# Two-layer transformer encoder with memory attention and squared-ReLU MLP

A Trainium2 kernel in Tile, and a series of changes to it. Each change is traced through the code, then its result is given.

The kernel runs a list of weight chunks, `plan`: each 2048-column chunk is loaded into a `raw` tile, split by ScalarE and VectorE into `hi` and `lo` halves, and multiplied on TensorE with activations that are split the same way. "S" work accumulates a 128-row transposed block over all `KT` values of `k` in one PSUM tile of `ps_acc`; "M" work accumulates one 512-column block in two such tiles, one per token tile, over four chunks. Each finished block calls its `done` function, which evacuates PSUM into SBUF (for the first four memory-key blocks through `later`), and follow-up steps such as attention, transposes and norms are queued with `later` and released by `tick`, which the main loop calls once per half chunk. The last two chunks of the last down block run token tile by token tile, so that `finish` can normalise and store each tile as soon as its sum is complete. Dependencies between engines are tracked on the tiles, and the tile framework generates the semaphore waits and the slot reuse.

## The inputs

The reference program's inputs, by name, type and shape:

~~~text
x: float32 [1, 256, 2048]
mem: float32 [1, 256, 2048]
mem_norm: float32 [2048]
attn_norm: float32 [2, 2048]
mlp_norm: float32 [2, 2048]
a_w_in: float32 [1, 2048, 5120]
a_rpb: float32 [1, 12, 15, 31]
b_w_in: float32 [1, 2048, 3072]
b_q_norm: float32 [1, 128]
b_k_norm: float32 [1, 128]
w_mem_kv: float32 [2, 2048, 1024]
w_o: float32 [2, 2048, 2048]
w_up: float32 [2, 2048, 8192]
w_down: float32 [2, 8192, 2048]
final_norm: float32 [2048]
~~~

## The kernel

This version passes the check below.

~~~python
import math
from contextlib import ExitStack
import numpy as np
import concourse.bass as bass
import concourse.tile as tile
from concourse import mybir
from concourse._compat import with_exitstack
F32 = mybir.dt.float32
F32R = mybir.dt.float32r
AF = mybir.ActivationFunctionType
ALU = mybir.AluOpType
AX = mybir.AxisListType
P = 128
D = 2048
SEQ = 256
NT = SEQ // P
KT = D // P
DFF = 8192
HD = 128
NH = 12
NKV = 4
NMH = 4
GRID_W = 64
WIN_H, WIN_W = 8, 16
ROWS = SEQ // GRID_W
THETA = 10000.0
EPS = 1e-6
SCALE = HD**-0.5
CH = 2048
HALF = CH // 2
PARTS = 4
MASKED = -1e30
C_COS = 0
C_SIN = C_COS + NT * HD
C_QN = C_SIN + NT * HD
C_KN = C_QN + HD
C_END = C_KN + HD
XW = KT * SEQ
G_MEM, G_A0, G_A1, G_M0, G_M1 = range(5)
BJ = ROWS + 2
class Work:
    def __init__(self, kind, src, acts, first, begins, last, start, done):
        self.kind, self.src, self.acts = kind, src, acts
        self.first, self.begins, self.last, self.start, self.done = first, begins, last, start, done
@with_exitstack
def encoder_kernel(ctx: ExitStack, tc: tile.TileContext, t: dict, out: bass.AP):
    nc = tc.nc
    const = ctx.enter_context(tc.tile_pool(name="const", bufs=1))
    wpool = ctx.enter_context(tc.tile_pool(name="wpool", bufs=1))
    big = ctx.enter_context(tc.tile_pool(name="big", bufs=2))
    keep = ctx.enter_context(tc.tile_pool(name="keep", bufs=1))
    work = ctx.enter_context(tc.tile_pool(name="work", bufs=2))
    small = ctx.enter_context(tc.tile_pool(name="small", bufs=3))
    ps_acc = ctx.enter_context(tc.tile_pool(name="ps_acc", bufs=4, space=bass.MemoryType.PSUM))
    ps_att = ctx.enter_context(tc.tile_pool(name="ps_att", bufs=4, space=bass.MemoryType.PSUM))
    gains = const.tile([P, 5 * KT], F32, name="gains")
    nc.sync.dma_start(gains, t["gains"])
    h = keep.tile([P, NT, D], F32, name="h")
    mem0 = h.rearrange("p a b -> p (a b)")
    raws = [wpool.tile([P, CH], F32, tag="raw", bufs=3, name=f"raw{c}") for c in range(2)]
    for j in range(8):
        s = slice(j * 512, (j + 1) * 512)
        nc.sync.dma_start(mem0[:, s], t["memT"][:, s])
        if j % 2 == 0:
            s = slice(j * 256, (j + 2) * 256)
            for c in range(2):
                nc.sync.dma_start(raws[c][:, s], t["w_km0"][c][:, s])
    ident = const.tile([P, P], F32, name="ident")
    ones = work.tile([P, P], F32, tag="pT", name="ones")
    nc.gpsimd.memset(ones, 1.0)
    mhalf = const.tile([P, 8], F32, name="mhalf")
    nc.gpsimd.memset(mhalf, -0.5)
    warm = const.tile([P, 1], F32, name="warm")
    nc.scalar.activation(warm, mhalf[:, :1], AF.Exp)
    def gain(which, k):
        return gains[:, which * KT + k : which * KT + k + 1]
    box: dict = {}
    plan: list[Work] = []
    halves = []
    state = {"prep": 0, "tick": 0}
    pending: list = []
    LOOK = 3
    def new_half(i):
        hi = wpool.tile([P, HALF], F32R, tag="hi", bufs=4, name=f"hi{i}")
        lo = wpool.tile([P, HALF], F32R, tag="lo", bufs=4, name=f"lo{i}")
        halves.append((hi, lo))
        return hi, lo
    def prep_to(n):
        while state["prep"] < min(n, 2 * len(plan)):
            i = state["prep"]
            c, hf = divmod(i, 2)
            if hf == 0:
                raw = wpool.tile([P, CH], F32, tag="raw", bufs=3, name=f"raw{c}")
                nc.sync.dma_start(raw, plan[c].src)
                state["raw"] = raw
            split(*new_half(i), state["raw"][:, hf * HALF : (hf + 1) * HALF])
            state["prep"] += 1
    pin = tc.keep_in_program_order
    def later(n, fn, *args):
        pending.append((state["tick"] + n, fn, args))
    def tick():
        state["tick"] += 1
        while True:
            due = [x for x in pending if x[0] <= state["tick"]]
            if not due:
                return
            pending.remove(due[0])
            due[0][1](*due[0][2])
    def m_products(w, hf, i, hi, lo, keep_order=False):
        acts = w.acts()
        for j in range(2):
            k = w.first + hf * 2 + j
            s = slice(j * 512, (j + 1) * 512)
            ah = acts[:, k, i * P : (i + 1) * P]
            al = acts[:, k, SEQ + i * P : SEQ + (i + 1) * P]
            st, sp = w.begins and hf == 0 and j == 0, w.last and hf == 1 and j == 1
            first = nc.tensor.matmul(w.ps[i], ah, hi[:, s], start=st, stop=False)
            if keep_order:
                pin(first)
            nc.tensor.matmul(w.ps[i], ah, lo[:, s], start=False, stop=False)
            nc.tensor.matmul(w.ps[i], al, hi[:, s], start=False, stop=sp)
    def s_products(w, k0, nk, hi, lo):
        acts, ps = w.acts(), w.ps
        for j in range(nk):
            k = k0 + j
            s = slice(j * P, (j + 1) * P)
            nc.tensor.matmul(ps, hi[:, s], acts[:, k, :], start=k == 0, stop=False)
            nc.tensor.matmul(ps[:, SEQ:], lo[:, s], acts[:, k, :SEQ], start=False, stop=k == KT - 1)
    def begin():
        box["memT"] = big.tile([P, KT, 512], F32R, tag="big", name="memT0")
        tiles = {}
        for w in plan[:2]:
            w.start(w)
        for q in range(4):
            for k in range(4 * q, 4 * q + 4):
                split_pair(box["memT"], mem0[:, k * SEQ : (k + 1) * SEQ], G_MEM, k)
                if k % 4 == 0:
                    for c, w in enumerate(plan[:2]):
                        if q % 2 == 0:
                            tiles[c] = new_half(2 * c + q // 2)
                        s = slice(q % 2 * 512, q % 2 * 512 + 512)
                        split(*(x[:, s] for x in tiles[c]), raws[c][:, q * 512 : (q + 1) * 512])
            for c, w in enumerate(plan[:2]):
                s = slice(q % 2 * 512, q % 2 * 512 + 512)
                s_products(w, 4 * q, 4, *(x[:, s] for x in tiles[c]))
        halves[:] = [None] * 4
        state["prep"] = 4
        for w in plan[:2]:
            w.done(w)
        for i in range(4):
            tick()
            prep_to(min(5 + i, 4 + LOOK))
    def run_plan():
        begin()
        n = 4
        for w in plan[2:-2]:
            w.start(w)
            for hf in range(2):
                prep_to(n + LOOK)
                hi, lo = halves[n]
                halves[n] = None
                if w.kind == "S":
                    s_products(w, hf * (KT // 2), KT // 2, hi, lo)
                else:
                    for i in range(NT):
                        m_products(w, hf, i, hi, lo)
                n += 1
                if hf == 1 and w.last:
                    w.done(w)
                tick()
        for i in range(NT):
            for c, w in enumerate(plan[-2:]):
                w.start(w)
                for hf in range(2):
                    m = n + 2 * c + hf
                    prep_to(m + LOOK)
                    m_products(w, hf, i, *halves[m], keep_order=True)
            plan[-1].done(plan[-1], i)
            tick()
    def add_s(src, acts, done):
        def start(w):
            w.ps = ps_acc.tile([P, 512], F32, tag="acc", name="ps_s")
        plan.append(Work("S", src, acts, 0, True, True, start, done))
    def add_m(srcs, acts, done):
        add_ms([(srcs, done)], acts, [(0, c) for c in range(len(srcs))])
    def add_ms(blocks, acts, order):
        ps = {}
        for n, (b, c) in enumerate(order):
            begins = all(o[0] != b for o in order[:n])
            def start(w, b=b, begins=begins):
                if begins:
                    ps[b] = [ps_acc.tile([P, 512], F32, tag="acc", name="ps_m") for _ in range(NT)]
                w.ps = ps[b]
            last = all(o[0] != b for o in order[n + 1 :])
            plan.append(Work("M", blocks[b][0][c], acts, c * 4, begins, last, start, blocks[b][1]))
    def split(dst_hi, dst_lo, src):
        nc.scalar.activation(dst_hi, src, AF.Copy)
        nc.vector.tensor_tensor(dst_lo, src, dst_hi.bitcast(F32), op=ALU.subtract)
    def rstd_of(ss, n, name):
        w = ss.shape[-1]
        v = small.tile([P, w], F32, tag="rs_v", name=f"{name}_v")
        nc.vector.tensor_scalar(v, ss, 1.0 / n, EPS, op0=ALU.mult, op1=ALU.add)
        r = small.tile([P, w], F32, tag="rs_r", name=f"{name}_r")
        nc.gpsimd.tensor_tensor(r, v, mhalf[:, :w], op=ALU.pow)
        return r
    def transposed(dst, srcs, ks, which):
        for a in range(0, len(ks), 2):
            pt = ps_att.tile([P, 2, SEQ], F32, tag="att", name="pt_n")
            for b, k in enumerate(ks[a : a + 2]):
                for i in range(NT):
                    nc.tensor.transpose(pt[:, b, i * P : (i + 1) * P], srcs[i][:, k * P : (k + 1) * P], ident)
            for b, k in enumerate(ks[a : a + 2]):
                split_pair(dst, pt[:, b, :], which, k)
    def split_pair(dst, src, which, k):
        g = gain(which, k)
        nc.scalar.activation(dst[:, k, :SEQ], src, AF.Copy, scale=g)
        nc.vector.scalar_tensor_tensor(dst[:, k, SEQ:], src, g, dst[:, k, :SEQ].bitcast(F32),
                                       op0=ALU.mult, op1=ALU.subtract)
    def along_free(r, res):
        dg = work.tile([P, NT, P], F32, tag="sc", bufs=3, name="diag")
        for i in range(NT):
            nc.vector.tensor_scalar(dg[:, i, :], ident, r[:, i : i + 1], None, op0=ALU.mult)
        pt = ps_att.tile([P, 512], F32, tag="att", name="pt_r")
        nc.tensor.matmul(pt[:, :SEQ], ones, dg.rearrange("p a b -> p (a b)"), start=True, stop=True)
        nc.vector.tensor_copy(res, pt[:, :SEQ])
    def summed(ps, name, row=None, factor=1.0):
        a = work.tile([P, SEQ], F32, tag="sum_a", name=f"{name}_a")
        nc.scalar.activation(a, ps[:, SEQ:], AF.Copy)
        s = work.tile([P, SEQ], F32, tag="sum_s", name=f"{name}_s")
        nc.vector.tensor_tensor(s, ps[:, :SEQ], a, op=ALU.add)
        if row is not None:
            nc.vector.scalar_tensor_tensor(s, s, factor, row, op0=ALU.mult, op1=ALU.mult)
        return s
    def attend(qT, kT, bias=None):
        sc_ps = ps_att.tile([P, NT, SEQ], F32, tag="att", name="sc_ps")
        for s in range(NT):
            i = NT - 1 - s
            qh, ql = qT[:, i * P : (i + 1) * P], qT[:, SEQ + i * P : SEQ + (i + 1) * P]
            nc.tensor.matmul(sc_ps[:, s, :], qh, kT[:, :SEQ], start=True, stop=False)
            nc.tensor.matmul(sc_ps[:, s, :], qh, kT[:, SEQ:], start=False, stop=False)
            nc.tensor.matmul(sc_ps[:, s, :], ql, kT[:, :SEQ], start=False, stop=True)
        sc = work.tile([P, NT, SEQ], F32, tag="sc", bufs=3, name="sc")
        nm = small.tile([P, NT], F32, tag="nm", name="nm")
        sm = small.tile([P, NT], F32, tag="sm", name="sm")
        if bias is not None:
            over = bass.AP(tensor=bias.tensor, offset=bias.offset,
                           ap=[bias.ap[0], [2 * GRID_W, NT], [1, SEQ]])
            nc.vector.tensor_tensor(sc, sc_ps, over, op=ALU.add)
        src = sc_ps if bias is None else sc
        nc.vector.tensor_reduce(nm, src, axis=AX.X, op=ALU.max, negate=True)
        for s in range(NT):
            nc.scalar.activation(sc[:, s, :], src[:, s, :], AF.Exp, bias=nm[:, s : s + 1],
                                 accum_out=sm[:, s : s + 1])
        rs = small.tile([P, NT], F32, tag="rs", name="rs")
        nc.vector.reciprocal(rs, sm)
        for s in range(NT):
            nc.vector.tensor_scalar(sc[:, s, :], sc[:, s, :], rs[:, s : s + 1], None, op0=ALU.mult)
        return sc
    def attend2(sc):
        pt = ps_att.tile([P, NT, SEQ], F32, tag="att", name="pt_a")
        for s in range(NT):
            i = NT - 1 - s
            for k in range(NT):
                nc.tensor.transpose(pt[:, k, i * P : (i + 1) * P], sc[:, s, k * P : (k + 1) * P], ident)
        pT = work.tile([P, 2, NT, SEQ], F32R, tag="pT", name="pT")
        split(pT[:, 0], pT[:, 1], pt)
        return pT
    def attend3(pT, v, head, cat):
        av = ps_att.tile([P, 512], F32, tag="att", name="av")
        for k in range(NT):
            nc.tensor.matmul(av[:, :SEQ], v(0, k), pT[:, 0, k, :], start=k == 0, stop=False)
            nc.tensor.matmul(av[:, :SEQ], v(0, k), pT[:, 1, k, :], start=False, stop=False)
            nc.tensor.matmul(av[:, :SEQ], v(1, k), pT[:, 0, k, :], start=False, stop=k == NT - 1)
        split(cat[:, head, :SEQ], cat[:, head, SEQ:], av[:, :SEQ])
    def attention(jobs, at, gap=1, lag=1):
        def step(n, job, prev):
            qT, kT, bias, v, head, cat = job
            if n == 0:
                res = attend(qT, kT, bias)
            elif n == 1:
                res = attend2(prev)
            else:
                return attend3(prev, v, head, cat)
            results[n, head] = res
        results = {}
        for t in range(len(jobs) + 2):
            for n in range(3):
                if 0 <= t - n < len(jobs):
                    j = t - n
                    later(at + gap * j + lag * n,
                          lambda n=n, job=jobs[j]: step(n, job, results.get((n - 1, job[4]))))
    ssq = [keep.tile([P, NT, 4], F32, name=f"ssq{i}") for i in range(4)]
    def get(name):
        return lambda: box[name]
    def keys(name):
        return keep.tile([P, NMH, 512], F32R, tag="keys", name=name)
    def values(pool, tag, name):
        return pool.tile([P, 2, NT, 512], F32R, tag=tag, name=name)
    def head_of(v, hd):
        return lambda part, kt: v[:, part, kt, hd * HD : (hd + 1) * HD]
    def put_values(v, ps, scale):
        for i in range(NT):
            r = scale[:, i : i + 1]
            nc.scalar.activation(v[:, 0, i, :], ps[i], AF.Copy, scale=r)
            nc.vector.scalar_tensor_tensor(v[:, 1, i, :], ps[i], r, v[:, 0, i, :].bitcast(F32),
                                           op0=ALU.mult, op1=ALU.subtract)
    def km_done(layer, hd):
        def f(w):
            if layer == 0:
                later((5, 5, 1, 1)[hd], put, w)
            else:
                put(w)
        def put(w):
            if hd == 0:
                box["km"] = keys("km")
            s = summed(w.ps, "km", box["mem_row"])
            split(box["km"][:, hd, :SEQ], box["km"][:, hd, SEQ:], s)
        return f
    def vm_done(w):
        box["vm"] = values(keep, "values", "vm")
        put_values(box["vm"], w.ps, box["mem_col"])
    def add_mem(layer):
        for hd in range(NMH):
            add_s(t[f"w_km{layer}"][hd], get("memT"), km_done(layer, hd))
        add_m([t[f"w_vm{layer}"][c] for c in range(4)], get("memT"), vm_done)
    mem_sq = work.tile([P, 512], F32, tag="b_o", bufs=3, name="mem_sq")
    def mem_squares(j):
        m = mem0[:, j * 512 : (j + 1) * 512]
        if j == 0:
            pin(nc.scalar.activation(mem_sq, m, AF.Square))
        else:
            y = work.tile([P, 512], F32, tag="b_y", name="mem_y")
            pin(nc.scalar.activation(y, m, AF.Square))
            nc.vector.tensor_tensor(mem_sq, mem_sq, y, op=ALU.add)
    def mem_stats():
        pt = ps_att.tile([P, 512], F32, tag="att", name="pt_m")
        for i in range(NT):
            for b in range(2):
                nc.tensor.matmul(pt[:, i : i + 1], mem_sq[:, b * SEQ + i * P : b * SEQ + (i + 1) * P], ones[:, :1],
                                 start=b == 0, stop=b == 1)
        box["mem_col"] = keep.tile([P, NT], F32, name="mem_col")
        nc.vector.tensor_copy(box["mem_col"], rstd_of(pt[:, :NT], D, "mem"))
        box["mem_row"] = keep.tile([P, SEQ], F32, name="mem_row")
        along_free(box["mem_col"], box["mem_row"])
    def mem_again(j):
        if j == 0:
            box["memT"] = big.tile([P, KT, 512], F32R, tag="big", name="memT1")
        m = work.tile([P, 2, SEQ], F32, tag="sc", bufs=3, name="mem_p")
        nc.sync.dma_start(m, t["memT"][:, j * 512 : (j + 1) * 512].rearrange("p (a b) -> p a b", a=2))
        for b in range(2):
            split_pair(box["memT"], m[:, b, :], G_MEM, 2 * j + b)
    def x_load():
        for i in range(NT):
            pin(nc.sync.dma_start(h[:, i, :], t["x"][i * P : (i + 1) * P, :]))
        box["xT"] = []
        for a in range(2):
            y = work.tile([P, 8, SEQ], F32, tag="l4", name="xT")
            pin(nc.sync.dma_start(y.rearrange("p a b -> p (a b)"), t["xT"][:, a * XW // 2 : (a + 1) * XW // 2]))
            box["xT"].append(y)
    def x_stats():
        ss = small.tile([P, NT], F32, tag="ss0", name="x_ss")
        for i in range(NT):
            for b in range(4):
                sq = work.tile([P, 512], F32, tag="b_y2", name="sq")
                nc.scalar.activation(sq, h[:, i, b * 512 : (b + 1) * 512], AF.Square, accum_out=ssq[0][:, i, b : b + 1])
        nc.vector.tensor_reduce(ss, ssq[0], axis=AX.X, op=ALU.add)
        box["x_col"] = keep.tile([P, NT], F32, name="x_col")
        nc.vector.tensor_copy(box["x_col"], rstd_of(ss, D, "x"))
        box["x_row"] = keep.tile([P, SEQ], F32, name="x_row")
        along_free(box["x_col"], box["x_row"])
    def x_norm(j):
        if j == 0:
            box["nT"] = big.tile([P, KT, 512], F32R, tag="big", name="nT0")
        for k in (2 * j, 2 * j + 1):
            split_pair(box["nT"], box["xT"][k // 8][:, k % 8, :], G_A0, k)
    add_mem(0)
    GH = 4
    def a_v_done(g):
        def f(w):
            box["v", g] = values(work, "l4", "va")
            put_values(box["v", g], w.ps, box["x_col"])
        return f
    def a_q_done(hd):
        def f(w):
            q = work.tile([P, 512], F32R, tag="b_y", name="qT")
            s = summed(w.ps, "q", box["x_row"], SCALE)
            split(q[:, :SEQ], q[:, SEQ:], s)
            box["q", hd] = q
        return f
    def a_k_done(hd):
        def f(w):
            k = work.tile([P, 512], F32R, tag="b_y2", name="kT")
            s = summed(w.ps, "k", box["x_row"])
            split(k[:, :SEQ], k[:, SEQ:], s)
            b = work.tile([P, BJ * GRID_W], F32, tag="b_o", bufs=3, name="bias")
            nc.sync.dma_start(b, t["bias"][hd])
            attention([(box.pop(("q", hd)), k, b, head_of(box["v", hd // GH], hd % GH), hd, box["cat"])], 1)
        return f
    def a_qm_done(hd):
        def f(w):
            if hd == 0:
                box["cat"] = big.tile([P, KT, 512], F32R, tag="big", name="cat0")
            q = work.tile([P, 512], F32R, tag="b_y", name="qmT")
            s = summed(w.ps, "qm", box["x_row"], SCALE)
            split(q[:, :SEQ], q[:, SEQ:], s)
            attention([(q, box["km"][:, hd, :], None, head_of(box["vm"], hd), NH + hd, box["cat"])], 1)
        return f
    for hd in range(NMH):
        add_s(t["w_aqm"][hd], get("nT"), a_qm_done(hd))
    for g in range(NH // GH):
        add_m([t["w_av"][g * 4 + c] for c in range(4)], get("nT"), a_v_done(g))
        for hd in range(g * GH, (g + 1) * GH):
            add_s(t["w_aq"][hd], get("nT"), a_q_done(hd))
            add_s(t["w_ak"][hd], get("nT"), a_k_done(hd))
    def sum_squares(which, i, nb):
        sq = work.tile([P, 512], F32, tag="b_y2", name="sq")
        nc.scalar.activation(sq, h[:, i, nb * 512 : (nb + 1) * 512], AF.Square,
                             accum_out=ssq[which][:, i, nb : nb + 1])
    def total(which):
        s = small.tile([P, NT], F32, tag="ss0", name="ss_t")
        nc.vector.tensor_reduce(s, ssq[which], axis=AX.X, op=ALU.add)
        return s
    def o_done(layer, nb):
        def f(w):
            which = 2 * layer
            for i in range(NT):
                hs = h[:, i, nb * 512 : (nb + 1) * 512]
                nc.vector.tensor_tensor(hs, w.ps[i], hs, op=ALU.add)
                sum_squares(which, i, nb)
            if nb == 0:
                box["hT"] = big.tile([P, KT, 512], F32R, tag="big", name=f"hT{layer}")
            later(1, transposed, box["hT"], [h[:, i, :] for i in range(NT)],
                  list(range(nb * 4, nb * 4 + 4)), (G_M0, G_M1)[layer])
            if nb == 3:
                def inv():
                    v = small.tile([P, NT], F32, tag="rs_v", name="mlp_v")
                    nc.vector.tensor_scalar(v, total(which), 1.0 / D, EPS, op0=ALU.mult, op1=ALU.add)
                    box["inv"] = keep.tile([P, NT], F32, tag="inv", name="inv")
                    nc.vector.reciprocal(box["inv"], v)
                later(2, inv)
        return f
    def up_done(layer, part, m):
        def f(w):
            if m == 0 and part == 0:
                box["h1"] = big.tile([P, KT, 512], F32R, tag="big", name=f"h1_{layer}")
            h1 = box["h1"]
            s = summed(w.ps, "up")
            r = work.tile([P, SEQ], F32, tag="pT", name="relu2")
            nc.vector.scalar_tensor_tensor(r, s, 0.0, s, op0=ALU.max, op1=ALU.mult)
            split(h1[:, m, :SEQ], h1[:, m, SEQ:], r)
            if part == PARTS - 1 and m == KT - 1:
                if layer == 0:
                    for j in range(8):
                        later(2 + 3 * j, mem_again, j)
                else:
                    later(2, load_gf)
        return f
    def load_gf():
        box["gf"] = big.tile([P, D], F32, tag="big", name="gf")
        nc.sync.dma_start(box["gf"], bass.AP(tensor=t["gf"].tensor, offset=t["gf"].offset, ap=[[0, P], [1, D]]))
    def times_gf(nb):
        s = slice(nb * 512, (nb + 1) * 512)
        for i in range(NT):
            nc.vector.tensor_tensor(h[:, i, s], h[:, i, s], box["gf"][:, s], op=ALU.mult)
    def down_done(layer, part, nb):
        def f(w):
            for i in range(NT):
                hs = h[:, i, nb * 512 : (nb + 1) * 512]
                nc.vector.scalar_tensor_tensor(hs, w.ps[i], box["inv"][:, i : i + 1], hs,
                                               op0=ALU.mult, op1=ALU.add)
            if part == PARTS - 1:
                for i in range(NT):
                    sum_squares(2 * layer + 1, i, nb)
                if layer == 1:
                    later(1, times_gf, nb)
                elif nb == 3:
                    def f2():
                        box["nT"] = big.tile([P, KT, 512], F32R, tag="big", name="nT1")
                        box["rstd"] = keep.tile([P, NT], F32, name="rstd1")
                        nc.vector.tensor_copy(box["rstd"], rstd_of(total(1), D, "n1"))
                    later(1, f2)
                    later(3, rope_load)
                    for b in range(4):
                        later(2 + 2 * b, lambda b=b: transposed(box["nT"], [h[:, i, :] for i in range(NT)],
                                                                list(range(b * 4, b * 4 + 4)), G_A1))
        return f
    def finish(w, i):
        last = slice(D - 512, D)
        hs = h[:, i, last]
        nc.vector.scalar_tensor_tensor(hs, w.ps[i], box["inv"][:, i : i + 1], hs, op0=ALU.mult, op1=ALU.add)
        sum_squares(3, i, 3)
        s = small.tile([P, 1], F32, tag="ss0", name="ss_f")
        nc.vector.tensor_reduce(s, ssq[3][:, i, :], axis=AX.X, op=ALU.add)
        r = rstd_of(s, D, "fin")
        nc.vector.scalar_tensor_tensor(hs, hs, r, box["gf"][:, last], op0=ALU.mult, op1=ALU.mult)
        for a in range(3):
            p = h[:, i, a * 512 : (a + 1) * 512]
            if a == 2:
                nc.vector.tensor_scalar(p, p, r, None, op0=ALU.mult)
            else:
                nc.scalar.activation(p, p, AF.Copy, scale=r)
        for a in (0, 3, 2, 1):
            c = slice(a * 512, (a + 1) * 512)
            (nc.sync if a > 1 else nc.scalar).dma_start(out[i * P : (i + 1) * P, c], h[:, i, c])
    def add_tail(layer):
        first, second, third, late = 3, 0, 1, 2
        for n in (0, 2):
            if n:
                order = [(b, c) for b in range(2) for c in range(4)]
            else:
                order = [(b, c) for b in range(2) for c in (first, second)]
                order += [(b, c) for c in (third, late) for b in range(2)]
            add_ms([([t[f"w_o{layer}"][nb * 4 + c] for c in range(4)], o_done(layer, nb)) for nb in (n, n + 1)],
                   get("cat"), order)
        for part in range(PARTS):
            for m in range(KT):
                add_s(t[f"w_up{layer}"][part * KT + m], get("hT"), up_done(layer, part, m))
            for nb in range(4):
                add_m([t[f"w_down{layer}"][(part * 4 + nb) * 4 + c] for c in range(4)], get("h1"),
                      finish if layer == 1 and part == PARTS - 1 and nb == 3 else down_done(layer, part, nb))
    add_tail(0)
    def rope_tables(name, c, factor=1.0):
        cst = box["cst"]
        g = cst[:, c : c + HD]
        cg = keep.tile([P, NT, HD], F32, tag="cos", name=f"cos_{name}")
        sg = keep.tile([P, NT, HD], F32, tag="sin", name=f"sin_{name}")
        gs = g.rearrange("p (a b c) -> p a b c", a=2, b=2)
        for i in range(NT):
            pin(nc.vector.scalar_tensor_tensor(cg[:, i, :], cst[:, C_COS + i * HD : C_COS + (i + 1) * HD], factor, g,
                                               op0=ALU.mult, op1=ALU.mult))
            s = cst[:, C_SIN + i * HD : C_SIN + (i + 1) * HD].rearrange("p (a b c) -> p a b c", a=2, b=2)
            d = sg[:, i, :].rearrange("p (a b c) -> p a b c", a=2, b=2)
            for b in range(2):
                pin(nc.vector.scalar_tensor_tensor(d[:, :, b, :], s[:, :, b, :], factor, gs[:, :, 1 - b, :],
                                                   op0=ALU.mult, op1=ALU.mult))
        box["rope"] = (cg, sg)
    def rope_load():
        box["cst"] = work.tile([P, C_END], F32, tag="l4", name="cst")
        pin(nc.sync.dma_start(box["cst"], t["cst"]))
        later(4, rope_tables, "k", C_KN)
    def heads_T(src, nh, dst):
        for a in range(0, nh, 2):
            pt = ps_att.tile([P, 2, SEQ], F32, tag="att", name="pt_h")
            for b in range(2):
                for i in range(NT):
                    nc.tensor.transpose(pt[:, b, i * P : (i + 1) * P],
                                        src[i][:, (a + b) * HD : (a + b + 1) * HD], ident)
            split(dst[:, a : a + 2, :SEQ], dst[:, a : a + 2, SEQ:], pt)
    def normed_heads(w):
        cg, sg = box["rope"]
        outs = []
        for i in range(NT):
            y2 = work.tile([P, 4, HD], F32, tag="b_y2", name="b_y2")
            ss = small.tile([P, 4], F32, tag="b_ss", name="b_ss")
            for j in range(4):
                nc.scalar.activation(y2[:, j, :], w.ps[i][:, j * HD : (j + 1) * HD], AF.Square,
                                     scale=box["rstd"][:, i : i + 1], accum_out=ss[:, j : j + 1])
            r = rstd_of(ss, HD, "b_r")
            nc.gpsimd.tensor_scalar(r, r, box["rstd"][:, i : i + 1], None, op0=ALU.mult)
            y = work.tile([P, 4, HD], F32, tag="b_y", name="b_y")
            for j in range(4):
                nc.scalar.activation(y[:, j, :], w.ps[i][:, j * HD : (j + 1) * HD], AF.Copy, scale=r[:, j : j + 1])
            o = work.tile([P, 4, HD], F32, tag="b_o", bufs=3, name="b_o")
            nc.vector.tensor_tensor(o, y, cg[:, i, None, :].to_broadcast([P, 4, HD]), op=ALU.mult)
            yv = y.rearrange("p h (a b c) -> p h a b c", a=2, b=2)
            y2v = y2.rearrange("p h (a b c) -> p h a b c", a=2, b=2)
            sv = sg[:, i, :].rearrange("p (a b c) -> p a b c", a=2, b=2)
            for a in range(2):
                for b in range(2):
                    nc.vector.tensor_tensor(y2v[:, :, a, b, :], yv[:, :, a, 1 - b, :],
                                            sv[:, None, a, b, :].to_broadcast([P, 4, 32]), op=ALU.mult)
            nc.vector.tensor_tensor(o, o, y2, op=ALU.add)
            outs.append(o.rearrange("p a b -> p (a b)"))
        return outs
    def b_k_done(w):
        outs = normed_heads(w)
        box["kT"] = keys("kT1")
        later(1, heads_T, outs, NKV, box["kT"])
        later(3, rope_tables, "q", C_QN, SCALE)
    def b_v_done(w):
        box["vb"] = values(keep, "values", "vb")
        put_values(box["vb"], w.ps, box["rstd"])
    def b_q_done(blk):
        def f(w):
            outs = normed_heads(w)
            qT = work.tile([P, 4, 512], F32R, tag="l4", name="qT1")
            later(1, heads_T, outs, 4, qT)
            kvs = [(blk * 4 + j) // (NH // NKV) for j in range(4)]
            attention([(qT[:, j, :], box["kT"][:, kv, :], None, head_of(box["vb"], kv), blk * 4 + j, box["cat"])
                       for j, kv in enumerate(kvs)], 1, 2, 3)
        return f
    def b_qm_done(w):
        outs = []
        rs = small.tile([P, NT], F32, tag="mx", name="qm_s")
        nc.vector.tensor_scalar(rs, box["rstd"], SCALE, None, op0=ALU.mult)
        for i in range(NT):
            y = work.tile([P, 4, HD], F32, tag="b_y", name="b_ym").rearrange("p a b -> p (a b)")
            nc.scalar.activation(y, w.ps[i], AF.Copy, scale=rs[:, i : i + 1])
            outs.append(y)
        qT = work.tile([P, 4, 512], F32R, tag="l4", name="qmT1")
        box["cat"] = big.tile([P, KT, 512], F32R, tag="big", name="cat1")
        later(1, heads_T, outs, NMH, qT)
        attention([(qT[:, j, :], box["km"][:, j, :], None, head_of(box["vm"], j), NH + j, box["cat"])
                   for j in range(NMH)], 1, 0, 0)
    def blocks(nb):
        return [t["w_b"][nb * 4 + c] for c in range(4)]
    add_mem(1)
    add_m(blocks(5), get("nT"), b_qm_done)
    add_m(blocks(3), get("nT"), b_k_done)
    add_m(blocks(4), get("nT"), b_v_done)
    for blk in range(3):
        add_m(blocks(blk), get("nT"), b_q_done(blk))
    add_tail(1)
    for j in range(8):
        later(1 + j // 2, mem_squares, j)
    later(2, lambda: pin(nc.sync.dma_start(ident, t["ident"])))
    later(5, mem_stats)
    later(5, x_load)
    for j in range(8):
        later(8 + j, x_norm, j)
    later(10, x_stats)
    run_plan()
    assert not pending, pending
def s_chunks(w):
    n = w.shape[1] // P
    return np.ascontiguousarray(w.reshape(KT, P, n, P).transpose(2, 1, 0, 3)).reshape(n, P, CH)
def m_chunks(w):
    k, n = w.shape
    x = w.reshape(k // D, 4, 4, P, n // 512, 512).transpose(0, 4, 1, 3, 2, 5)
    return np.ascontiguousarray(x).reshape(-1, P, CH)
def by_feature(x):
    return np.ascontiguousarray(x.T.reshape(KT, P, SEQ).transpose(1, 0, 2)).reshape(P, XW)
def columns(v):
    return np.ascontiguousarray(v.reshape(KT, P).T)
def expanded_bias(rpb):
    nh = rpb.shape[0]
    cols = np.arange(GRID_W)
    c0 = np.clip(cols - WIN_W // 2, 0, GRID_W - WIN_W)
    inside = (cols[None, :] >= c0[:, None]) & (cols[None, :] < c0[:, None] + WIN_W)
    dc = np.clip(cols[None, :] - cols[:, None] + WIN_W - 1, 0, 2 * WIN_W - 2)
    res = np.full((nh, 2, GRID_W, BJ, GRID_W), MASKED, np.float32)
    for r in range(2):
        for j in range(BJ):
            dr = j + ROWS + 1 - r
            res[:, r, :, j, :] = np.where(inside[None], rpb[:, dr][:, dc], np.float32(MASKED))
    return res.reshape(nh, P, BJ * GRID_W)
def rope_angles():
    tok = np.arange(SEQ)
    half = HD // 2
    inv = np.power(np.float32(THETA), -np.arange(0, half, 2, dtype=np.float32) / np.float32(half)).astype(np.float32)
    row = (tok // GRID_W).astype(np.float32)[:, None] * inv
    col = (tok % GRID_W).astype(np.float32)[:, None] * inv
    ang = np.concatenate([row, row, col, col], axis=1)
    sign = np.repeat(np.array([-1, 1, -1, 1], np.float32), half // 2)
    return np.cos(ang).astype(np.float32), (np.sin(ang) * sign).astype(np.float32)
def kernel(**inputs):
    import concourse.bacc as _bacc
    from concourse.bass_utils import run_bass_kernel_spmd as _run
    a = {k: np.asarray(v) for k, v in inputs.items()}
    a_in, b_in = a["a_w_in"][0], a["b_w_in"][0]
    mix, memw = NH * HD, NMH * HD
    cos, sin = rope_angles()
    def by_tile(x):
        return x.reshape(NT, P, HD).transpose(1, 0, 2).reshape(P, NT * HD)
    cst = np.concatenate(
        [by_tile(cos), by_tile(sin)]
        + [np.broadcast_to(a[n][0][None, :], (P, HD)) for n in ("b_q_norm", "b_k_norm")],
        axis=1,
    )
    arrays = {
        "x": np.ascontiguousarray(a["x"][0]),
        "xT": by_feature(a["x"][0]),
        "memT": by_feature(a["mem"][0]),
        "gains": np.concatenate([columns(v) for v in (a["mem_norm"], *a["attn_norm"], *a["mlp_norm"])], axis=1),
        "ident": np.eye(P, dtype=np.float32),
        "cst": np.ascontiguousarray(cst),
        "gf": np.ascontiguousarray(a["final_norm"]),
        "bias": expanded_bias(a["a_rpb"][0]),
        "w_aq": s_chunks(a_in[:, :mix]),
        "w_ak": s_chunks(a_in[:, mix : 2 * mix]),
        "w_av": m_chunks(a_in[:, 2 * mix : 3 * mix]),
        "w_aqm": s_chunks(a_in[:, 3 * mix :]),
        "w_b": m_chunks(b_in),
    }
    for i in range(2):
        arrays[f"w_km{i}"] = s_chunks(a["w_mem_kv"][i][:, :memw])
        arrays[f"w_vm{i}"] = m_chunks(a["w_mem_kv"][i][:, memw:])
        arrays[f"w_o{i}"] = m_chunks(a["w_o"][i])
        arrays[f"w_up{i}"] = s_chunks(a["w_up"][i])
        arrays[f"w_down{i}"] = m_chunks(a["w_down"][i])
    nc = _bacc.Bacc("TRN2", target_bir_lowering=False, num_devices=1)
    t = {
        n: nc.dram_tensor(f"in_{n}", v.shape, mybir.dt.from_np(v.dtype), kind="ExternalInput").ap()
        for n, v in arrays.items()
    }
    out = nc.dram_tensor("out_0", (SEQ, D), F32, kind="ExternalOutput").ap()
    with tile.TileContext(nc, schedule_with_timeline_sim=True) as tc:
        encoder_kernel(tc, t, out)
    r = _run(nc, [{f"in_{n}": v for n, v in arrays.items()}], core_ids=[0])
    return r.results[0]["out_0"].reshape(1, SEQ, D)
~~~

## The check

Each version is built for the chip and then run in the instruction-level simulator with its race detector on. The run must end, and the outputs must be finite and agree with the reference within bounds. A version can fail by a data race (a PSUM bank conflict among them), a semaphore race, a deadlock, NaN or inf, wrong values, a read of memory that it has not written, or a refusal by the build. The simulator fills memory that was never written with NaN and refuses most reads of bytes that still belong to an earlier tile. Tile gives a tile its slot at its first write; tiles of one tag take their slots in the order in which the code first writes them, while other ready work may be reordered; a deadlock over slots is found when the kernel is built.

## Change 1, to the kernel above

~~~diff
--- before.py
+++ after.py
@@ -289,7 +289,7 @@
                     j = t - n
                     later(at + gap * j + lag * n,
                           lambda n=n, job=jobs[j]: step(n, job, results.get((n - 1, job[4]))))
-    ssq = [keep.tile([P, NT, 4], F32, name=f"ssq{i}") for i in range(4)]
+    ssq = [keep.tile([P, NT, 4 + i // 3], F32, name=f"ssq{i}") for i in range(4)]
     def get(name):
         return lambda: box[name]
     def keys(name):
~~~

The tile `ssq[3]` gets five columns per token tile in place of four, while `ssq[0]` to `ssq[2]` keep four. Two things are to be checked: whether the `sum_squares` calls and `total` still agree on the columns of `ssq[0]` to `ssq[2]`, and whether every column of `ssq[3]` that the `tensor_reduce` in `finish` reads has been written before it.

The width is `4 + i // 3`, which is 4 for `i` 0, 1 and 2. `x_stats` writes columns 0 to 3 of `ssq[0]`, and `o_done` and `down_done` call `sum_squares` with `nb` 0 to 3 on `ssq[0]`, `ssq[1]` and `ssq[2]`. The reductions in `x_stats` and in `total` read these tiles whole, so they read four columns, all written. These three tiles agree with their users.

For `i` 3 the width is 5. The writers of `ssq[3]` are `sum_squares(2 * layer + 1, i, nb)` for layer 1 with `nb` 0, 1 and 2, and `sum_squares(3, i, 3)` in `finish`. Each writes `ssq[which][:, i, nb : nb + 1]`, so columns 0 to 3 are filled. No line writes column 4.

`finish` then reduces `ssq[3][:, i, :]`, which now spans columns 0 to 4. Its first call, for token tile 0, reads column 4 of memory that nothing has written. On a chip the sum of squares would take in whatever bytes lie there, and `r` could be wrong.

Verdict: it reads memory that it has not written, or goes out of bounds.

Result: the version read memory that it had not written, or went out of bounds.

~~~text
RuntimeError: Attempt to read data for sbuf tensor ssq3_110 (id: 17) accessed memory that's partially uninitialized
~~~

## Change 2, to the kernel above

~~~diff
--- before.py
+++ after.py
@@ -68,6 +68,9 @@
     ident = const.tile([P, P], F32, name="ident")
     ones = work.tile([P, P], F32, tag="pT", name="ones")
     nc.gpsimd.memset(ones, 1.0)
+    idle = ps_att.tile([P, P], F32, tag="att", name="idle")
+    for _ in range(11):
+        nc.tensor.matmul(idle, ones, ones, start=True, stop=True)
     mhalf = const.tile([P, 8], F32, name="mhalf")
     nc.gpsimd.memset(mhalf, -0.5)
     warm = const.tile([P, 1], F32, name="warm")
@@ -106,19 +109,20 @@
                 return
             pending.remove(due[0])
             due[0][1](*due[0][2])
-    def m_products(w, hf, i, hi, lo, keep_order=False):
+    def m_products(w, hf, i, hi, lo, keep_order=False, ps=None, c0=0, n=512):
         acts = w.acts()
+        ps = w.ps[i] if ps is None else ps
         for j in range(2):
             k = w.first + hf * 2 + j
-            s = slice(j * 512, (j + 1) * 512)
+            s = slice(j * 512 + c0, j * 512 + c0 + n)
             ah = acts[:, k, i * P : (i + 1) * P]
             al = acts[:, k, SEQ + i * P : SEQ + (i + 1) * P]
             st, sp = w.begins and hf == 0 and j == 0, w.last and hf == 1 and j == 1
-            first = nc.tensor.matmul(w.ps[i], ah, hi[:, s], start=st, stop=False)
+            first = nc.tensor.matmul(ps, ah, hi[:, s], start=st, stop=False)
             if keep_order:
                 pin(first)
-            nc.tensor.matmul(w.ps[i], ah, lo[:, s], start=False, stop=False)
-            nc.tensor.matmul(w.ps[i], al, hi[:, s], start=False, stop=sp)
+            nc.tensor.matmul(ps, ah, lo[:, s], start=False, stop=False)
+            nc.tensor.matmul(ps, al, hi[:, s], start=False, stop=sp)
     def s_products(w, k0, nk, hi, lo):
         acts, ps = w.acts(), w.ps
         for j in range(nk):
@@ -168,14 +172,18 @@
                 if hf == 1 and w.last:
                     w.done(w)
                 tick()
-        for i in range(NT):
-            for c, w in enumerate(plan[-2:]):
-                w.start(w)
-                for hf in range(2):
-                    m = n + 2 * c + hf
-                    prep_to(m + LOOK)
-                    m_products(w, hf, i, *halves[m], keep_order=True)
-            plan[-1].done(plan[-1], i)
+        for w in plan[-2:]:
+            w.start(w)
+        for i in range(NT):
+            for b in range(i + 1):
+                c0, nc_ = b * 256, 512 // (i + 1)
+                ps = plan[-1].ps[i] if b == 0 else ps_acc.tile([P, 512], F32, tag="acc", name="ps_m")
+                for c, w in enumerate(plan[-2:]):
+                    for hf in range(2):
+                        m = n + 2 * c + hf
+                        prep_to(m + LOOK)
+                        m_products(w, hf, i, *halves[m], keep_order=True, ps=ps[:, :nc_], c0=c0, n=nc_)
+                plan[-1].done(plan[-1], i, ps[:, :nc_], c0, nc_, b == i)
             tick()
     def add_s(src, acts, done):
         def start(w):
@@ -289,7 +297,7 @@
                     j = t - n
                     later(at + gap * j + lag * n,
                           lambda n=n, job=jobs[j]: step(n, job, results.get((n - 1, job[4]))))
-    ssq = [keep.tile([P, NT, 4], F32, name=f"ssq{i}") for i in range(4)]
+    ssq = [keep.tile([P, NT, 4 + i // 3], F32, name=f"ssq{i}") for i in range(4)]
     def get(name):
         return lambda: box[name]
     def keys(name):
@@ -484,15 +492,22 @@
                         later(2 + 2 * b, lambda b=b: transposed(box["nT"], [h[:, i, :] for i in range(NT)],
                                                                 list(range(b * 4, b * 4 + 4)), G_A1))
         return f
-    def finish(w, i):
-        last = slice(D - 512, D)
+    def finish(w, i, ps, c0, n, ends):
+        last = slice(D - 512 + c0, D - 512 + c0 + n)
         hs = h[:, i, last]
-        nc.vector.scalar_tensor_tensor(hs, w.ps[i], box["inv"][:, i : i + 1], hs, op0=ALU.mult, op1=ALU.add)
-        sum_squares(3, i, 3)
+        nc.vector.scalar_tensor_tensor(hs, ps, box["inv"][:, i : i + 1], hs, op0=ALU.mult, op1=ALU.add)
+        sq = work.tile([P, 512], F32, tag="b_y2", name="sq")
+        nc.scalar.activation(sq[:, :n], hs, AF.Square, accum_out=ssq[3][:, i, 3 + c0 // 256 : 4 + c0 // 256])
+        if not ends:
+            nc.vector.tensor_tensor(hs, hs, box["gf"][:, last], op=ALU.mult)
+            return
         s = small.tile([P, 1], F32, tag="ss0", name="ss_f")
-        nc.vector.tensor_reduce(s, ssq[3][:, i, :], axis=AX.X, op=ALU.add)
+        nc.vector.tensor_reduce(s, ssq[3][:, i, : 4 + i], axis=AX.X, op=ALU.add)
         r = rstd_of(s, D, "fin")
         nc.vector.scalar_tensor_tensor(hs, hs, r, box["gf"][:, last], op0=ALU.mult, op1=ALU.mult)
+        if c0:
+            p = h[:, i, D - 512 : D - 512 + c0]
+            nc.vector.tensor_scalar(p, p, r, None, op0=ALU.mult)
         for a in range(3):
             p = h[:, i, a * 512 : (a + 1) * 512]
             if a == 2:
~~~

Eleven matmuls into `idle` are added at the start, and the last down block's second token tile is computed and finished in two 256-column pieces, the second in a new `ps_acc` tile. Two things are to be checked: whether each `ps` handed to `finish` holds the products of all `KT` values of `k` from a cleared start, and whether `finish` reads only written columns of `ssq[3]`.

The last block has four works of four `k` each. `run_plan` runs the first two in its main loop, so `k` 0 to 7 are already summed over all 512 columns of `plan[-1].ps[0]` and `ps[1]`. The tail adds `k` 8 to 15. For `i` 0, and for `i` 1 with `b` 0, `ps` is that same tile, so the sums are complete.

For `i` 1 with `b` 1, `ps` is a new `ps_acc` tile. `st` needs `w.begins`, which is true only for the block's first work, so no matmul into this tile carries `start`. The tag has four slots; four tiles back stands a `ps_m` of the block with `nb` 2, whose matmuls set the written-bits of all 512 columns. The Trainium skill's page "PSUM — Partial Sum Buffer" says that such a matmul adds where the bit is set, so the first one reads the earlier tile's bytes. A chip would add that old sum. The missing `k` 0 to 7 are a second fault, which would surface only later, in the values.

`finish` reads columns 0 to 3 of `ssq[3]` for `i` 0 and 0 to 4 for `i` 1, all written. The eleven `idle` matmuls carry `start` and have no reader.

Verdict: it reads memory that it has not written, or goes out of bounds.

Result: the version read memory that it had not written, or went out of bounds.

~~~text
RuntimeError: Attempt to read data for psum tensor ps_m_17564 (id: 401) accessed memory that's potentially conflicting with
  - ps_m_17269 (line 200, id: 397)
~~~

## Change 3, to the kernel above

~~~diff
--- before.py
+++ after.py
@@ -68,6 +68,9 @@
     ident = const.tile([P, P], F32, name="ident")
     ones = work.tile([P, P], F32, tag="pT", name="ones")
     nc.gpsimd.memset(ones, 1.0)
+    idle = ps_att.tile([P, P], F32, tag="att", name="idle")
+    for _ in range(11):
+        nc.tensor.matmul(idle, ones, ones, start=True, stop=True)
     mhalf = const.tile([P, 8], F32, name="mhalf")
     nc.gpsimd.memset(mhalf, -0.5)
     warm = const.tile([P, 1], F32, name="warm")
@@ -473,6 +476,8 @@
                     sum_squares(2 * layer + 1, i, nb)
                 if layer == 1:
                     later(1, times_gf, nb)
+                    if nb == 2:
+                        later(2, begun_norm)
                 elif nb == 3:
                     def f2():
                         box["nT"] = big.tile([P, KT, 512], F32R, tag="big", name="nT1")
@@ -484,6 +489,11 @@
                         later(2 + 2 * b, lambda b=b: transposed(box["nT"], [h[:, i, :] for i in range(NT)],
                                                                 list(range(b * 4, b * 4 + 4)), G_A1))
         return f
+    def begun_norm():
+        s = small.tile([P, NT], F32, tag="ss0", name="ss_f")
+        nc.vector.tensor_reduce(s, ssq[3][:, :, :3], axis=AX.X, op=ALU.add)
+        box["begun"] = keep.tile([P, NT], F32, name="begun")
+        nc.vector.tensor_scalar(box["begun"], s, 1.0 / D, EPS, op0=ALU.mult, op1=ALU.add)
     def finish(w, i):
         last = slice(D - 512, D)
         hs = h[:, i, last]
@@ -501,7 +511,7 @@
                 nc.scalar.activation(p, p, AF.Copy, scale=r)
         for a in (0, 3, 2, 1):
             c = slice(a * 512, (a + 1) * 512)
-            (nc.sync if a > 1 else nc.scalar).dma_start(out[i * P : (i + 1) * P, c], h[:, i, c])
+            (nc.scalar if a == 1 else nc.sync).dma_start(out[i * P : (i + 1) * P, c], h[:, i, c])
     def add_tail(layer):
         first, second, third, late = 3, 0, 1, 2
         for n in (0, 2):
~~~

Eleven matmuls into `idle` are added at the start, `begun_norm` computes a partial mean square into `box["begun"]`, and the first output column block moves to the `nc.sync` queue. Two things are to be checked: whether `idle` reads `ones` after its `memset` and hands its `att` slot on, and whether the three columns of `ssq[3]` that `begun_norm` reads are written before it runs.

`idle` is the first `att` tile to be written. Its eleven matmuls read `ones`, which `nc.gpsimd.memset(ones, 1.0)` writes before them, and that tracked read-after-write makes TensorE wait for it. Each matmul carries `start=True`, so none adds to old contents. Nothing reads `idle`; its slot is released after the last matmul, and `ps_att` has three others. `ones` stays live, because `mem_stats` and `along_free` still read it.

`down_done` for layer 1, last part, runs `sum_squares(3, i, nb)` for both `i` and `nb` 0, 1 and 2. With `nb` 2 it then queues `times_gf` one tick ahead and `begun_norm` two ticks ahead. The first tick follows at once, and the second comes after the first half of the next block's first work. By then all six entries of `ssq[3][:, :, :3]` have their writers ahead of the `tensor_reduce`. The squares were taken before `times_gf`. `box["begun"]` has its own `keep` tile, and no line reads it.

The output change alters only the queue of block 0; each store still waits for the writes of `h[:, i, c]`, and the four blocks are disjoint.

Verdict: it passes the check.

Result: the version passed the check.

## Change 4, on top of change 3

~~~diff
--- before.py
+++ after.py
@@ -498,10 +498,11 @@
         last = slice(D - 512, D)
         hs = h[:, i, last]
         nc.vector.scalar_tensor_tensor(hs, w.ps[i], box["inv"][:, i : i + 1], hs, op0=ALU.mult, op1=ALU.add)
-        sum_squares(3, i, 3)
-        s = small.tile([P, 1], F32, tag="ss0", name="ss_f")
-        nc.vector.tensor_reduce(s, ssq[3][:, i, :], axis=AX.X, op=ALU.add)
-        r = rstd_of(s, D, "fin")
+        sq = work.tile([P, 512], F32, tag="b_y2", name="sq")
+        v = small.tile([P, 1], F32, tag="rs_v", name="fin_v")
+        nc.vector.tensor_tensor_reduce(sq, hs, hs, 1.0 / D, box["begun"][:, i : i + 1], ALU.mult, ALU.add, v)
+        r = small.tile([P, 1], F32, tag="rs_r", name="fin_r")
+        nc.gpsimd.tensor_tensor(r, v, mhalf[:, :1], op=ALU.pow)
         nc.vector.scalar_tensor_tensor(hs, hs, r, box["gf"][:, last], op0=ALU.mult, op1=ALU.mult)
         for a in range(3):
             p = h[:, i, a * 512 : (a + 1) * 512]
~~~

In `finish`, the Square activation and the reduction over `ssq[3]` are replaced by one `tensor_tensor_reduce` that starts from `box["begun"]`, followed directly by the power on `nc.gpsimd`. Two things are to be checked: whether `begun_norm` has filled `box["begun"]` before either call of `finish` reads it, and whether `v` comes out as the mean square over all `D` columns plus `EPS`, each term scaled once.

`down_done` with `nb` 2 queues `begun_norm` two ticks ahead. One tick follows that call directly; the next comes after the first half of the last block's first work. Three more halves of that block run in the main loop before the tail calls `finish`, so `box["begun"]` exists and its writer is traced ahead of both readers. The tracked dependency makes each `tensor_tensor_reduce` wait for that write.

`begun_norm` sums columns 0 to 2 of `ssq[3]`, which hold the squares of the first 1536 columns taken before `times_gf`, and forms `s` × 1/D + `EPS`. In `finish`, `hs` has received its `w.ps[i]` term and has not yet been multiplied by `gf`. Its 512 squares enter with scale `1.0 / D` and are added to `box["begun"][:, i : i + 1]`. So `v` covers 1536 + 512 = 2048 = `D` columns, each scaled by 1/D once, with `EPS` added once.

The `nc.gpsimd` power then applies `mhalf`, −0.5, directly, and the scaling that `rstd_of` would do is already inside `v`. `sq` is written and has no reader.

Verdict: it passes the check.

Result: the version passed the check.
